# Two-layer macaron transformer trunk with dilated attention, pooling and RMS norms

A Trainium2 kernel in Tile, and a series of changes to it. Each change is traced through the code, then its result is given.

The kernel keeps the activation `x` in SBUF as eight [128, 512] chunks and runs, for each of two layers, `ffn`, `mix` and a second `ffn`, then `finale`. Each weight in `order` is loaded by `load`, split by `divide` into a high and a low F32R part, and used in three matmuls by `mm3` or `values`; `take` hands the weights out in the fixed `order` and prepares them two units ahead. PSUM holds four tags, A to D, of two banks each, and SBUF tags `t4`, `t2` and `t3` have 24, 28 and 8 slots. In `mix`, generators for projections and pooling are advanced between the score, softmax and gather steps of the twelve heads, and the list `later` delays vector work until `flush`. Semaphores follow from the tile accesses, and `tc.manual_schedule()` keeps the written order on each engine.

## The inputs

The reference program's inputs, by name, type and shape:

~~~text
x: float32 [1, 512, 1024]
positions: int32 [1, 512]
ffn1_norm: float32 [2, 1024]
ffn1_w_gate: float32 [2, 1024, 2816]
ffn1_w_up: float32 [2, 1024, 2816]
ffn1_w_down: float32 [2, 2816, 1024]
mix_norm: float32 [2, 1024]
w_in: float32 [2, 1024, 2560]
pool_w: float32 [2, 4, 64, 64]
pool_scale: float32 [2, 256]
w_out: float32 [2, 1024, 1024]
ffn2_norm: float32 [2, 1024]
ffn2_w_gate: float32 [2, 1024, 2816]
ffn2_w_up: float32 [2, 1024, 2816]
ffn2_w_down: float32 [2, 2816, 1024]
final_norm: float32 [1024]
~~~

## The kernel

This version passes the check below.

~~~python
import math
from contextlib import ExitStack
import numpy as np
import concourse.bass as bass
import concourse.tile as tile
from concourse import mybir
from concourse._compat import with_exitstack
F32 = mybir.dt.float32
F32R = mybir.dt.float32r
I32 = mybir.dt.int32
AF = mybir.ActivationFunctionType
ALU = mybir.AluOpType
P = 128
S = 512
D = 1024
DEPTH = 2
KD = D // P
FF = 2816
NF = FF // P
HD = 64
NH = 12
NPAIR = NH // 2
AW = NH * HD
PW = 256
EPS = 1e-6
BIG = -1.0e30
PATTERNS = ((128, 1), (512, 4), (2048, 16))
POOL_WINDOWS = (2, 4, 8, 16)
INV_FREQ = [1.0, 0.1939227432012558, 0.03760603070259094, 0.007292664609849453,
            0.0014142135623842478, 0.00027424818836152554, 5.3182957344688475e-05,
            1.0313385246263351e-05]
GW = S + 3 * P
FG = (((0, 6), (6, 11)), ((11, 17), (17, 22)))
TWO_PI = 2.0 * math.pi
C1 = 6.28125
C2 = float(np.float32(np.int32(round((TWO_PI - C1) * 2.0**21)) / 2.0**21))
C3 = TWO_PI - C1 - C2
MAGIC = 1.5 * 2.0**23
SWAP = [(i + 8 if i < 8 else i - 8 if i < 16 else i) for i in range(32)]
def shape_constants():
    p = np.arange(P)
    x = np.arange(GW)
    delta = np.abs(p[:, None] + 3 * P - x[None, :])
    count = np.zeros(delta.shape, np.int64)
    for window, dil in PATTERNS:
        count += (delta <= window // 2) & (delta % dil == 0)
    bias = np.full(delta.shape, BIG, np.float64)
    bias[count > 0] = 8.0 * np.log(count[count > 0])
    pos = np.arange(S)
    icnt = np.zeros((P, 2, S), np.float32)
    for g, w in enumerate(POOL_WINDOWS):
        lo = np.maximum(pos - w // 2, 0)
        hi = np.minimum(pos + w - 1 - w // 2, S - 1)
        icnt[(g % 2) * 64:(g % 2) * 64 + 64, g // 2, :] = 1.0 / (hi - lo + 1)
    col = np.zeros((P, 2), np.float32)
    for r in range(P):
        d = r % HD
        if d < 16:
            col[r, 0] = INV_FREQ[d % 8]
            col[r, 1] = -1.0 if d < 8 else 1.0
    return bias.astype(np.float32), icnt, col, np.eye(P, dtype=np.float32)
@with_exitstack
def trunk(ctx: ExitStack, tc: tile.TileContext, a: dict):
    nc = tc.nc
    const = ctx.enter_context(tc.tile_pool(name="const", bufs=1))
    sb = ctx.enter_context(tc.tile_pool(name="sb", bufs=1))
    psum = ctx.enter_context(tc.tile_pool(name="psum", bufs=1, space=bass.MemoryType.PSUM))
    NW, NT, WARM = 24, 28, 10
    def t4(shape, dt, name):
        return sb.tile(shape, dt, tag="t4", name=name, bufs=NW)
    def t2(shape, dt, name):
        return sb.tile(shape, dt, tag="t2", name=name, bufs=NT)
    def t3(shape, dt, name):
        return sb.tile(shape, dt, tag="t3", name=name, bufs=8)
    def bank(tag, name):
        return psum.tile([P, S], F32, tag=tag, name=name, bufs=2)
    x = [const.tile([P, S], F32, name=f"x{c}") for c in range(KD)]
    vecs = const.tile([P, a["vecs"].shape[1]], F32, name="vecs")
    ident = const.tile([P, P], F32, name="ident")
    col = const.tile([P, 2], F32, name="col")
    gbias = const.tile([P, GW], F32, name="gbias")
    ones = const.tile([P, 1], F32, name="ones")
    npow = const.tile([P, 4], F32, name="npow")
    cosT = const.tile([P, S], F32, name="cosT")
    sinT = const.tile([P, S], F32, name="sinT")
    def gain(n, c):
        return vecs[:, n * KD + c:n * KD + c + 1]
    def pscale(l, c):
        o = (3 * DEPTH + 1) * KD + 2 * l + c
        return vecs[:, o:o + 1]
    def startup(norm):
        nc.scalar.dma_start(x[0], a["xT"][0])
        load(2)
        nc.gpsimd.dma_start(vecs, a["vecs"])
        nc.vector.memset(ones, 1.0 / D)
        nc.vector.memset(npow, -0.5)
        idle = t2([P, S], F32, "idle")
        nc.gpsimd.memset(idle, 0.0)
        spark = t2([P, S], F32R, "spark")
        nc.scalar.activation(spark, idle, AF.Copy)
        for c in range(1, KD):
            nc.scalar.dma_start(x[c], a["xT"][c])
        load()
        warm = bank("D", "warm")
        for _ in range(WARM):
            nc.tensor.matmul(warm, spark[:, 0:P], spark, start=True, stop=True)
        for c in range(KD):
            norm.scaled(c)
            if c < 2:
                divide(c)
                flush()
            if c == 5:
                divide()
                flush()
    def tables():
        nc.scalar.dma_start(ident, a["ident"])
        nc.scalar.dma_start(col, a["col"])
        nc.scalar.dma_start(gbias, a["bias"])
        pi = t2([P, S], I32, "pos_i")
        pos = a["positions"]
        nc.scalar.dma_start(pi, bass.AP(tensor=pos.tensor, offset=pos.offset, ap=[[0, P], [1, S]]))
        ang = t2([P, S], F32, "ang")
        k = t2([P, S], F32, "kmul")
        nc.vector.tensor_copy(ang, pi)
        nc.vector.tensor_scalar(ang, ang, col[:, 0:1], None, op0=ALU.mult)
        nc.vector.tensor_scalar(k, ang, 1.0 / TWO_PI, MAGIC, op0=ALU.mult, op1=ALU.add)
        nc.vector.tensor_scalar(k, k, MAGIC, None, op0=ALU.subtract)
        for c in (C1, C2, C3):
            nc.vector.scalar_tensor_tensor(ang, k, -c, ang, op0=ALU.mult, op1=ALU.add)
        pif = float(np.float32(3.1415925))
        nc.vector.tensor_scalar(ang, ang, pif, -pif, op0=ALU.min, op1=ALU.max)
        nc.scalar.activation(sinT, ang, AF.Sin)
        nc.scalar.activation(k, ang, AF.Sin, scale=0.5)
        nc.vector.tensor_tensor(k, k, k, op=ALU.mult)
        nc.vector.tensor_scalar(cosT, k, -2.0, 1.0, op0=ALU.mult, op1=ALU.add)
        nc.vector.tensor_scalar(sinT, sinT, col[:, 1:2], None, op0=ALU.mult)
    order = []
    for l in range(DEPTH):
        def ffn_units(i):
            gu = [(("g", i, l, f, s), a[f"gu{i}"][l, f, s], D, t4) for f in range(NF) for s in range(2)]
            dn = [[(("d", i, l, d, f0), a[f"dn{i}"][l, d, :, f0 * P:f1 * P], (f1 - f0) * P, t3)
                   for d in range(KD) for f0, f1 in part] for part in FG]
            n = NF + 2
            return gu[:n] + dn[0] + gu[n:] + dn[1]
        vu = [[(("v", l, hf, g), a["wv"][l, hf, g], 768, t4) for g in range(4)] for hf in range(2)]
        qk = [(("qk", l, p_, s), a["wqk"][l, p_, s], D, t4) for p_ in range(NPAIR) for s in range(2)]
        pu = [(("p", l, c), a["wp"][l, c], D, t4) for c in range(2)]
        wo = [(("o", l, d), a["wo"][l, d], D, t4) for d in range(KD)]
        order += ffn_units(1) + vu[0] + qk[:2] + vu[1] + pu[:1] + qk[2:] + pu[1:] + wo + ffn_units(2)
    raws, parts = [], []
    later = []
    def flush():
        todo = later[:]
        del later[:]
        for f in todo:
            f()
    AHEAD_RAW, AHEAD = 3, 2
    def load(pieces=1):
        key, src, n, mk = order[len(raws)]
        raw = mk([P, n], F32, f"raw{len(raws)}")
        for z in range(pieces):
            o, e = z * n // pieces, (z + 1) * n // pieces
            nc.sync.dma_start(raw[:, o:e], src[:, o:e])
        raws.append(raw)
    def divide(half=None):
        i = len(parts) - 1 if half == 1 else len(parts)
        key, src, n, mk = order[i]
        if half == 1:
            hi, lo = parts[i]
        else:
            hi = mk([P, n], F32R, f"whi{i}")
            lo = mk([P, n], F32R, f"wlo{i}")
            parts.append((hi, lo))
        o, e = (0, n) if half is None else (half * n // 2, (half + 1) * n // 2)
        raw = raws[i]
        nc.scalar.activation(hi[:, o:e], raw[:, o:e], AF.Copy)
        later.append(lambda: nc.vector.tensor_tensor(lo[:, o:e], raw[:, o:e], hi[:, o:e].bitcast(F32),
                                                     op=ALU.subtract))
        if half != 0:
            raws[i] = None
    taken = [0]
    deferring = [False]
    def take(*key):
        i = taken[0]
        assert order[i][0] == key, (order[i][0], key)
        taken[0] += 1
        while len(parts) < min(i + AHEAD + 1, len(order)):
            while len(raws) < min(len(parts) + AHEAD_RAW, len(order)):
                load()
            divide()
            if not deferring[0]:
                flush()
        w, parts[i] = parts[i], None
        return w
    def mm3(ps, w, o, act, start, stop):
        hi, lo = w
        nc.tensor.matmul(ps, hi[:, o:o + P], act[0], start=start, stop=False)
        nc.tensor.matmul(ps, hi[:, o:o + P], act[1], start=False, stop=False)
        nc.tensor.matmul(ps, lo[:, o:o + P], act[0], start=False, stop=stop)
    def planes(t):
        return t[:, 0, :], t[:, 1, :]
    def split(dst, src, scale=None):
        hi, lo = dst
        if scale is None:
            nc.scalar.activation(hi, src, AF.Copy)
            nc.vector.tensor_tensor(lo, src, hi.bitcast(F32), op=ALU.subtract)
        else:
            nc.scalar.activation(hi, src, AF.Copy, scale=scale)
            nc.vector.scalar_tensor_tensor(lo, src, scale, hi.bitcast(F32), op0=ALU.mult, op1=ALU.subtract)
    def split_later(dst, src, then=None):
        hi, lo = dst
        nc.scalar.activation(hi, src, AF.Copy)
        def rest():
            nc.vector.tensor_tensor(lo, src, hi.bitcast(F32), op=ALU.subtract)
            if then is not None:
                then()
        later.append(rest)
    class Norm:
        def __init__(self, n, name):
            self.n, self.name, self.h, self.acc = n, name, [None] * KD, None
            self.order = list(range(KD))
        def scaled(self, c):
            h = planes(t4([P, 2, S], F32R, f"h_{self.name}_{c}"))
            split(h, x[c], gain(self.n, c))
            self.h[c] = h
        def chunk(self, c):
            if self.n is not None:
                self.scaled(c)
            self.square(c)
        def square(self, c):
            sq = t2([P, S], F32, f"sq_{self.name}_{c}")
            nc.scalar.activation(sq, x[c], AF.Square)
            if self.acc is None:
                self.acc = sq
            else:
                nc.vector.tensor_tensor(self.acc, self.acc, sq, op=ALU.add)
        def finish_col(self):
            nm = self.name
            ms = bank("D", f"ms_{nm}")
            for t in range(4):
                nc.tensor.matmul(ms[:, t:t + 1], self.acc[:, t * P:(t + 1) * P], ones,
                                 start=True, stop=True)
            r = const.tile([P, 4], F32, tag="rcol", name=f"rcol_{nm}", bufs=2)
            nc.vector.tensor_scalar(r, ms[:, 0:4], EPS, None, op0=ALU.add)
            nc.gpsimd.tensor_tensor(r, r, npow, op=ALU.pow)
            self.col = r
        def finish_row(self):
            nm = self.name
            rb = bank("D", f"rb_{nm}")
            for t in range(4):
                nc.tensor.transpose(rb[:, t * P:(t + 1) * P], self.col[:, t:t + 1].to_broadcast([P, P]), ident)
            rs = const.tile([P, S], F32, tag="rstd", name=f"rstd_{nm}", bufs=1)
            nc.vector.tensor_copy(rs, rb)
            self.row = rs
    rot = [0]
    def nextbank(name):
        t = "ABC"[rot[0] % 3]
        rot[0] += 1
        return bank(t, name)
    def ffn(which, l, norm, nxt, first=False):
        nm = f"f{which}{l}"
        acts = [None] * NF
        def product(f, s):
            ps = nextbank(f"p{'gu'[s]}_{nm}_{f}")
            w = take("g", which, l, f, s)
            ks = norm.order if f == 0 else range(KD)
            for n, k in enumerate(ks):
                mm3(ps, w, k * P, norm.h[k], n == 0, n == KD - 1)
            return ps
        def activate(f, pg, pu):
            g = t2([P, S], F32, f"gs_{nm}_{f}")
            u = t2([P, S], F32, f"us_{nm}_{f}")
            nc.vector.tensor_tensor(g, pg, norm.row, op=ALU.mult)
            nc.scalar.activation(g, g, AF.Silu)
            nc.vector.tensor_tensor(u, pu, norm.row, op=ALU.mult)
            nc.vector.tensor_tensor(u, u, g, op=ALU.mult)
            act = (t2([P, S], F32R, f"ah_{nm}_{f}"), t2([P, S], F32R, f"al_{nm}_{f}"))
            split(act, u)
            acts[f] = act
        def gate_up(f):
            activate(f, product(f, 0), product(f, 1))
        def gate_up_first():
            pg0 = product(0, 0)
            if first:
                for c in range(KD):
                    norm.square(c)
            else:
                norm.finish_col()
            pu0 = product(0, 1)
            if first:
                norm.finish_col()
                tables()
            pg1 = product(1, 0)
            norm.finish_row()
            activate(0, pg0, pu0)
            activate(1, pg1, product(1, 1))
        def down(d, groups):
            f_first, f_last = groups[0][0], groups[-1][1] - 1
            ps = nextbank(f"pd_{nm}_{d}_{f_first}")
            for (f0, f1) in groups:
                w = take("d", which, l, d, f0)
                for f in range(f0, f1):
                    mm3(ps, w, (f - f0) * P, acts[f], f == f_first, f == f_last)
            nc.vector.scalar_tensor_tensor(x[d], ps, 0.5, x[d], op0=ALU.mult, op1=ALU.add)
        gate_up_first()
        for f in range(2, NF // 2 + 1):
            gate_up(f)
        for d in range(KD):
            down(d, FG[0])
        for f in range(NF // 2 + 1, NF):
            gate_up(f)
        for d in range(KD):
            down(d, FG[1])
            nxt.chunk(d)
    def mix(l, norm, nxt):
        nm = f"m{l}"
        rc = const.tile([P, S], F32, tag="rc", name=f"rc_{nm}")
        rsn = const.tile([P, S], F32, tag="rsn", name=f"rsn_{nm}")
        h = norm.h
        kk, qq, vv = {}, {}, {}
        y = [None] * KD
        yh = [None] * KD
        def values(half):
            tags = "AABB"
            ps = [bank(tags[t], f"pv_{nm}_{half}_{t}") for t in range(4)]
            for g in range(4):
                hi, lo = take("v", l, half, g)
                for t in range(4):
                    for k in (2 * g, 2 * g + 1):
                        o = (k % 2) * 384
                        for n, (p_, q_) in enumerate(((0, hi), (0, lo), (1, hi))):
                            nc.tensor.matmul(ps[t][:, :384], h[k][p_][:, t * P:(t + 1) * P], q_[:, o:o + 384],
                                             start=(k == 0 and n == 0), stop=(k == KD - 1 and n == 2))
                if g < 3:
                    yield
            if half == 0:
                norm.finish_col()
            for t in range(4):
                yield "tail"
                v = t3([P, 6, 2, HD], F32R, f"v_{nm}_{half}_{t}")
                src = ps[t][:, :384].rearrange("p (h d) -> p h d", d=HD)
                rcol = norm.col[:, t:t + 1]
                nc.scalar.activation(v[:, :, 0, :], src, AF.Copy, scale=rcol)
                nc.vector.scalar_tensor_tensor(v[:, :, 1, :], src, rcol, v[:, :, 0, :].bitcast(F32),
                                               op0=ALU.mult, op1=ALU.subtract)
                vv[half, t] = v
        def project(w, ps):
            for k in range(KD):
                mm3(ps, w, k * P, h[k], k == 0, k == KD - 1)
                if k % 2 and k < KD - 1:
                    yield
        def qk(pr, s, before=None, tag="A"):
            name = f"{'qk'[s]}_{nm}_{pr}"
            ps = bank(tag, f"pp_{name}")
            yield from project(take("qk", l, pr, s), ps)
            if before is not None:
                before()
                yield "tail"
            t = t2([P, S], F32, f"ra_{name}")
            sh = t2([P, S], F32, f"rb_{name}")
            nc.vector.tensor_tensor(t, ps, rc, op=ALU.mult)
            nc.vector.stream_shuffle(sh, ps, SWAP)
            nc.gpsimd.tensor_tensor(sh, sh, rsn, op=ALU.mult)
            nc.gpsimd.tensor_tensor(t, t, sh, op=ALU.add)
            hl = t4([P, 2, S], F32R, f"hl_{name}")
            yield "tail"
            yield
            def stacks():
                for j in range(2):
                    hd = 2 * pr + j
                    src = hl[j * HD:(j + 1) * HD].bitcast(F32)
                    if s == 0:
                        st = t4([P, 2, S], F32R, f"qq_{nm}_{hd}")
                        nc.sync.dma_start(st[0:HD].bitcast(F32), src)
                        nc.sync.dma_start(st[HD:P].bitcast(F32), src)
                        qq[hd] = st
                    else:
                        st = t2([P, S], F32R, f"kk_{nm}_{hd}")
                        nc.sync.dma_start(st[0:HD].bitcast(F32), src[:, 0, :])
                        nc.sync.dma_start(st[HD:P].bitcast(F32), src[:, 1, :])
                        kk[hd] = st
            split_later(planes(hl), t, stacks)
        den, nmx, ex, pp, po, rden = {}, {}, {}, {}, {}, {}
        def scores(hd, it):
            name = f"{nm}_{hd}"
            if it == 0:
                den[hd] = const.tile([P, 4], F32, tag="den", name=f"den_{name}", bufs=3)
                nmx[hd] = const.tile([P, 4], F32, tag="nmx", name=f"nmx_{name}", bufs=3)
                ex[hd] = []
            ps = bank("B", f"ps_{name}_{it}")
            for z in range(2):
                nc.tensor.matmul(ps, qq[hd][:, z, it * P:(it + 1) * P], kk[hd], start=(z == 0), stop=(z == 1))
            e = t2([P, S], F32, f"e_{name}_{it}")
            o = (3 - it) * P
            nc.vector.tensor_tensor_reduce(e, ps, gbias[:, o:o + S], -0.125, 3.0e38,
                                           ALU.add, ALU.min, nmx[hd][:, it:it + 1])
            nc.scalar.activation(e, e, AF.Exp, bias=nmx[hd][:, it:it + 1], scale=-1.0,
                                 accum_out=den[hd][:, it:it + 1])
            ex[hd].append(e)
        def weigh(hd, jt):
            name = f"{nm}_{hd}"
            pt = bank("C", f"pt_{name}_{jt}")
            for it in range(4):
                nc.tensor.transpose(pt[:, it * P:(it + 1) * P], ex[hd][it][:, jt * P:(jt + 1) * P], ident)
            t = (t2([P, S], F32R, f"ph_{name}_{jt}"), t2([P, S], F32R, f"pl_{name}_{jt}"))
            split_later(t, pt)
            pp[hd, jt] = t
            if jt == 3:
                pr, j = divmod(hd, 2)
                if j == 0:
                    rden[pr] = t2([P, 4, 2, HD], F32, f"rden_{nm}_{pr}")
                r = const.tile([P, 4], F32, tag="rd", name=f"rd_{name}", bufs=2)
                nc.vector.reciprocal(r, den[hd])
                nc.vector.tensor_copy(rden[pr][:, :, j, :], r.unsqueeze(2).to_broadcast([P, 4, HD]))
        def gather(hd, jt):
            if jt == 0:
                po[hd] = bank("D", f"po_{nm}_{hd}")
            v, (ph, pl) = vv[hd // 6, jt], pp.pop((hd, jt))
            wide = lambda: nc.tensor.matmul(po[hd], v[:, hd % 6].rearrange("p z d -> p (z d)"), ph,
                                            start=(jt == 0), stop=(jt == 3))
            if jt < 3:
                wide()
            nc.tensor.matmul(po[hd][0:HD], v[:, hd % 6, 0, :], pl, start=False, stop=False)
            if jt == 3:
                wide()
                combine(hd)
        def combine(hd):
            pr, j = divmod(hd, 2)
            name = f"{nm}_{hd}"
            if j == 0:
                y[2 + pr] = t2([P, S], F32, f"y_{nm}_{pr}")
            y0 = y[2 + pr]
            tl = t2([P, S], F32, f"tl_{name}")
            nc.scalar.activation(tl[0:HD], po[hd][HD:P], AF.Copy)
            later.append(lambda: nc.vector.tensor_tensor(y0[j * HD:(j + 1) * HD], po[hd][0:HD], tl[0:HD],
                                                         op=ALU.add))
        def normalise(pr):
            rd = bank("D", f"rdt_{nm}_{pr}")
            for it in range(4):
                nc.tensor.transpose(rd[:, it * P:(it + 1) * P], rden[pr][:, it].rearrange("p j d -> p (j d)"), ident)
            later.append(lambda: nc.vector.tensor_tensor(y[2 + pr], y[2 + pr], rd, op=ALU.mult))
        def prepare(c):
            if c in (1, 6, 7):
                yh[c] = (t2([P, S], F32R, f"yhh_{nm}_{c}"), t2([P, S], F32R, f"yhl_{nm}_{c}"))
            else:
                yh[c] = planes(t4([P, 2, S], F32R, f"yh_{nm}_{c}"))
            split_later(yh[c], y[c])
        def pool(c, tag="A"):
            name = f"pool_{nm}_{c}"
            ps = bank(tag, f"pp_{name}")
            yield from project(take("p", l, c), ps)
            W = S + 16
            v = t4([P, W], F32, f"v_{name}")
            nc.gpsimd.memset(v[:, 0:8], 0.0)
            nc.gpsimd.memset(v[:, S + 8:W], 0.0)
            nc.vector.tensor_tensor(v[:, 8:S + 8], ps, norm.row, op=ALU.mult)
            ic = t2([P, S], F32, f"ic_{name}")
            nc.sync.dma_start(ic, a["icnt"][:, c])
            raw = t2([P, P], F32, f"pwr_{name}")
            nc.gpsimd.memset(raw, 0.0)
            for g in range(2):
                nc.sync.dma_start(raw[g * 64:(g + 1) * 64, g * 64:(g + 1) * 64], a["pool_w"][l, 2 * c + g])
            s = t4([P, W], F32, f"s_{name}")
            r = t4([P, W], F32, f"r_{name}")
            add = lambda o, i, sh, lo, n: nc.gpsimd.tensor_tensor(
                o[:, lo:lo + n], i[:, lo - sh[0]:lo - sh[0] + n], i[:, lo + sh[1]:lo + sh[1] + n], op=ALU.add)
            add(s, v, (1, 0), 1, W - 1)
            if c == 0:
                add(r, s, (1, 1), 8, S)
                first, second = s, r
            else:
                add(r, s, (1, 1), 2, W - 3)
                add(s, r, (2, 2), 4, W - 7)
                add(r, s, (4, 4), 8, S)
                first, second = s, r
            yield "tail"
            yield
            yield
            yield
            m = t2([P, S], F32, f"m_{name}")
            nc.vector.tensor_tensor(m[0:64], first[0:64, 8:S + 8], ic[0:64], op=ALU.mult)
            nc.vector.tensor_tensor(m[64:P], second[64:P, 8:S + 8], ic[64:P], op=ALU.mult)
            nc.vector.tensor_tensor(m, m, v[:, 8:S + 8], op=ALU.subtract)
            pw = (t2([P, P], F32R, f"pwh_{name}"), t2([P, P], F32R, f"pwl_{name}"))
            split_later(pw, raw)
            yield
            d = (t2([P, S], F32R, f"dh_{name}"), t2([P, S], F32R, f"dl_{name}"))
            split_later(d, m)
            yield
            yield
            po_ = bank("D", f"po_{name}")
            mm3(po_, pw, 0, d, True, True)
            yc = t2([P, S], F32, f"y_{name}")
            nc.scalar.activation(yc, po_, AF.Copy, scale=pscale(l, c))
            y[c] = yc
        wo, pso = {}, {}
        def out(d, ks):
            if d not in wo:
                wo[d] = take("o", l, d)
                pso[d] = bank("AABBCCAA"[d], f"po_{nm}_{d}")
            for k in ks:
                mm3(pso[d], wo[d], k * P, yh[k], k == 0, k == 7)
        def residual(d):
            nc.vector.tensor_tensor(x[d], pso[d], x[d], op=ALU.add)
            nxt.chunk(d)
        live = []
        def advance():
            said = []
            for g in list(live):
                said.append(next(g, "end"))
                if said[-1] == "end":
                    live.remove(g)
            return said
        def run(gen):
            live.append(gen)
            while True:
                flush()
                if advance()[-1] is not None:
                    break
        def scaled_tables():
            norm.finish_row()
            nc.vector.tensor_tensor(rc, cosT, norm.row, op=ALU.mult)
            nc.vector.tensor_tensor(rsn, sinT, norm.row, op=ALU.mult)
        deferring[0] = True
        run(values(0))
        run(qk(0, 0, before=scaled_tables, tag="C"))
        run(qk(0, 1, tag="C"))
        run(values(1))
        run(pool(0, tag="C"))
        run(qk(1, 0, tag="C"))
        fill = [qk(1, 1)]
        for p_ in range(2, NPAIR):
            fill += [qk(p_, 0), qk(p_, 1)]
        fill += [pool(1)]
        plan = {(9, 1): (0,), (9, 2): (2,), (9, 3): (3,), (10, 0): (4,), (10, 2): (5,), (12, 0): (1,), (12, 2): (6,)}
        work = {(10, 0): ((0, (0, 2)),), (10, 1): ((1, (0, 2)),), (10, 2): ((0, (3, 4)),), (10, 3): ((1, (3, 4)),),
                (11, 1): ((0, (5,)),), (11, 3): ((1, (5,)),),
                (12, 0): ((2, (0, 2, 3)),), (12, 1): ((2, (4, 5)), (0, (1,))),
                (12, 2): ((3, (0, 2, 3)),), (12, 3): ((3, (4, 5, 1)),)}
        for s in range(NH + 1):
            if s < len(fill):
                live.append(fill[s])
            for q in range(4):
                if s < NH:
                    scores(s, q)
                flush()
                if q < 2 and s > 1:
                    gather(s - 2, q + 2)
                if q == 0 and s >= 4 and s % 2 == 0:
                    normalise((s - 4) // 2)
                for c in plan.get((s, q), ()):
                    prepare(c)
                for d, ks in work.get((s, q), ()):
                    out(d, ks)
                advance()
                if s > 0:
                    weigh(s - 1, q)
                    if q > 1:
                        gather(s - 1, q - 2)
        assert not live
        flush()
        gather(NH - 1, 2)
        out(0, (6,))
        out(1, (1, 6))
        gather(NH - 1, 3)
        flush()
        normalise(NPAIR - 1)
        flush()
        prepare(7)
        flush()
        out(2, (1, 6))
        out(3, (6,))
        out(4, (0, 2, 3, 4, 5, 1, 6))
        deferring[0] = False
        flush()
        nxt.order = [0, 5, 1, 6, 2, 7, 3, 4]
        for d in nxt.order:
            out(d, (7,) if d < 5 else (0, 2, 3, 4, 5, 1, 6, 7))
            residual(d)
    def finale(norm):
        tok = [bank("ABCD"[i // 2], f"tok{i}") for i in range(6)]
        gx = [None] * KD
        def turn(c):
            for t in range(3):
                nc.tensor.transpose(tok[2 * t + c // 4][:, c % 4 * P:(c % 4 + 1) * P], gx[c][:, t * P:(t + 1) * P], ident)
        for c in range(KD):
            gx[c] = t2([P, S], F32, f"gx{c}")
            nc.scalar.activation(gx[c], x[c], AF.Copy, scale=gain(3 * DEPTH, c))
            turn(c)
        norm.finish_col()
        tok += [bank("ABCD"[i // 2], f"tok{i}") for i in range(6, 8)]
        for c in range(KD):
            nc.tensor.transpose(tok[6 + c // 4][:, c % 4 * P:(c % 4 + 1) * P], gx[c][:, 3 * P:], ident)
        for i in range(8):
            t, e = divmod(i, 2)
            o = t2([P, S], F32, f"o{i}")
            scale = norm.col[:, t:t + 1]
            if e == 0:
                nc.scalar.activation(o, tok[i], AF.Copy, scale=scale)
                nc.scalar.dma_start(a["out"][t, :, :S], o)
            else:
                nc.vector.tensor_scalar(o, tok[i], scale, None, op0=ALU.mult)
                nc.sync.dma_start(a["out"][t, :, S:], o)
    norms = [[Norm(3 * l + i, f"n{l}{i}") for i in range(3)] for l in range(DEPTH)]
    last = Norm(None, "nf")
    with tc.manual_schedule():
        startup(norms[0][0])
        for l in range(DEPTH):
            n1, n2, n3 = norms[l]
            ffn(1, l, n1, n2, l == 0)
            mix(l, n2, n3)
            ffn(2, l, n3, norms[l + 1][0] if l + 1 < DEPTH else last)
        finale(last)
def kernel(**inputs):
    import concourse.bacc as bacc
    from concourse.bass_utils import run_bass_kernel_spmd
    v = {k: np.asarray(t) for k, t in inputs.items()}
    L = DEPTH
    arrays = {}
    def tiles(w, m=P):
        l, k, n = w.shape
        return w.reshape(l, k // P, P, n // m, m).transpose(0, 3, 2, 1, 4)
    arrays["xT"] = v["x"][0].T.reshape(KD, P, S)
    arrays["positions"] = v["positions"]
    for i in (1, 2):
        g, u = tiles(v[f"ffn{i}_w_gate"]), tiles(v[f"ffn{i}_w_up"])
        arrays[f"gu{i}"] = np.stack([g, u], axis=2).reshape(L, NF, 2, P, D)
        arrays[f"dn{i}"] = tiles(v[f"ffn{i}_w_down"]).reshape(L, KD, P, FF)
    w = v["w_in"]
    arrays["wp"] = tiles(w[:, :, :PW]).reshape(L, 2, P, D)
    q = tiles(w[:, :, PW:PW + AW]).reshape(L, NPAIR, P, D)
    k = tiles(w[:, :, PW + AW:PW + 2 * AW]).reshape(L, NPAIR, P, D)
    arrays["wqk"] = np.stack([q, k], axis=2)
    wv = tiles(w[:, :, PW + 2 * AW:], 384)
    arrays["wv"] = wv.reshape(L, 2, P, 4, 2 * 384).transpose(0, 1, 3, 2, 4)
    arrays["wo"] = tiles(v["w_out"]).reshape(L, KD, P, D)
    arrays["pool_w"] = v["pool_w"]
    rows = []
    for l in range(L):
        rows += [v["ffn1_norm"][l], v["mix_norm"][l], v["ffn2_norm"][l]]
    rows.append(v["final_norm"])
    gains = np.concatenate(rows).reshape(-1, P).T
    ps = v["pool_scale"].reshape(-1, P).T
    arrays["vecs"] = np.concatenate([gains, ps], axis=1)
    arrays["bias"], arrays["icnt"], arrays["col"], arrays["ident"] = shape_constants()
    nc = bacc.Bacc("TRN2", target_bir_lowering=False, num_devices=1)
    feed, args = {}, {}
    for name, t in arrays.items():
        t = np.ascontiguousarray(t)
        feed[f"in_{name}"] = t
        args[name] = nc.dram_tensor(f"in_{name}", t.shape, mybir.dt.from_np(t.dtype), kind="ExternalInput").ap()
    args["out"] = nc.dram_tensor("out", (S // P, P, D), F32, kind="ExternalOutput").ap()
    with tile.TileContext(nc) as tc:
        trunk(tc, args)
    r = run_bass_kernel_spmd(nc, [feed], core_ids=[0])
    return np.asarray(r.results[0]["out"]).reshape(1, S, D)
~~~

## The check

Each version is built for the chip and then run in the instruction-level simulator with its race detector on. The run must end, and the outputs must be finite and agree with the reference within bounds. A version can fail by a data race (a PSUM bank conflict among them), a semaphore race, a deadlock, NaN or inf, wrong values, a read of memory that it has not written, or a refusal by the build. The simulator fills memory that was never written with NaN and refuses most reads of bytes that still belong to an earlier tile. Tile gives a tile its slot at its first write; tiles of one tag take their slots in the order in which the code first writes them, while other ready work may be reordered; a deadlock over slots is found when the kernel is built.

## Change 1, to the kernel above

~~~diff
--- before.py
+++ after.py
@@ -561,14 +561,14 @@
         flush()
         gather(NH - 1, 2)
         out(0, (6,))
-        out(1, (1, 6))
+        out(1, (6,))
         gather(NH - 1, 3)
         flush()
         normalise(NPAIR - 1)
         flush()
         prepare(7)
         flush()
-        out(2, (1, 6))
+        out(2, (6,))
         out(3, (6,))
         out(4, (0, 2, 3, 4, 5, 1, 6))
         deferring[0] = False
~~~

The change drops `k = 1` from the late calls `out(1, (1, 6))` and `out(2, (1, 6))`, leaving `(6,)` in each. Two things are to be checked: whether `pso[1]` and `pso[2]` each still receive all eight chunks of `yh` exactly once across `work` and the later `out` calls, and whether each accumulation still opens at `k == 0` and closes at `k == 7`.

`work` gives output 1 the chunks `(0, 2)`, `(3, 4)` and `(5,)`, and output 2 the chunks `(0, 2, 3)` and `(4, 5)`. The late calls now add `(6,)` to each, and the loop over `nxt.order` adds `(7,)`, since both indices are below 5. Each list is therefore 0, 2, 3, 4, 5, 6, 7, which is seven chunks of eight. `yh[1]`, which `pool(1)` and `prepare(1)` produce, meets neither `wo[1]` nor `wo[2]`. Outputs 0 and 3 still take k = 1 at `(12, 1)` and `(12, 3)`.

`out` passes `k == 0` as start and `k == 7` as stop. Both lists begin with 0 and end with 7, and a [P, S] F32 tile fills one 2 KiB bank, so no other group's start reaches these sums. The accumulations open and close properly, and nothing marks the absent term.

`residual(1)` and `residual(2)` then add short sums to `x[1]` and `x[2]`, features 128 to 383, in both layers. Every later norm and `ffn` reads them, so the kernel's result is wrong.

Verdict: it gives wrong values.

Result: the version gave wrong values.

~~~text
output 0 (1, 512, 1024): relative error 4.921e-01 (under 2e-2 is asked for); farthest at (0, 175, 330): -4.03912353515625 for 4.433210372924805
~~~

## Change 2, to the kernel above

~~~diff
--- before.py
+++ after.py
@@ -497,7 +497,7 @@
         def out(d, ks):
             if d not in wo:
                 wo[d] = take("o", l, d)
-                pso[d] = bank("AABBCCAA"[d], f"po_{nm}_{d}")
+                pso[d] = bank("AABBC"[d], f"po_{nm}_{d}") if d < 5 else nextbank(f"po_{nm}_{d}")
             for k in ks:
                 mm3(pso[d], wo[d], k * P, yh[k], k == 0, k == 7)
         def residual(d):
@@ -561,14 +561,14 @@
         flush()
         gather(NH - 1, 2)
         out(0, (6,))
-        out(1, (1, 6))
+        out(1, (6,))
         gather(NH - 1, 3)
         flush()
         normalise(NPAIR - 1)
         flush()
         prepare(7)
         flush()
-        out(2, (1, 6))
+        out(2, (6,))
         out(3, (6,))
         out(4, (0, 2, 3, 4, 5, 1, 6))
         deferring[0] = False
~~~

The change takes the banks of `pso[5]` to `pso[7]` from `nextbank` and shortens the late `out` calls for outputs 1 and 2 to `(6,)`. Two things are to be checked: whether each of `pso[5]` to `pso[7]` can get its slot without a `residual` that comes after its own `out`, and whether `pso[1]` and `pso[2]` sum every chunk of `yh` once.

`nextbank` returns `"ABC"[rot[0] % 3]`. Before the first `mix`, `ffn` has called it 44 times in `product` and 16 times in `down`, so the count stands at 60. `nxt.order` is `[0, 5, 1, 6, 2, 7, 3, 4]`, which gives `pso[5]` tag A, `pso[6]` tag B and `pso[7]` tag C. `residual(0)` stands before `out(5, ...)`, so A has a slot to give.

Tag B has two slots, held by `pso[2]` since `(12, 0)` and `pso[3]` since `(12, 2)`. One returns only after `residual(2)` or `residual(3)`, and these need the k = 7 matmuls of their outputs. Under `tc.manual_schedule()` those matmuls stand behind the ones of `out(6, ...)` on the tensor engine. So `pso[6]` waits for `residual(2)`, which waits for `out(2, (7,))`, which waits behind `pso[6]`. The circle is closed.

Outputs 1 and 2 collect 0, 2, 3, 4, 5, 6, 7 and lack k = 1. That second fault would spoil sums only when they run; the slot circle already stops the build.

Verdict: it deadlocks.

Result: the version deadlocked.

~~~text
DeadlockException: Deadlock detected!
Tile po_m0_6_4759 (needed by I-4760, InstMatmult from kernel.py::197) is waiting for a slot of tag 'B' of pool 'psum' (bufs=2); all of that tag's slots are held by po_m0_2_4538, po_m0_3_4592.
If the tiles on a line above must be live at the same time, raise bufs= for their tag or give some of them another tag.
  line 653, in kernel: with tile.TileContext(nc) as tc:
~~~

## Change 3, to the kernel above

~~~diff
--- before.py
+++ after.py
@@ -497,7 +497,7 @@
         def out(d, ks):
             if d not in wo:
                 wo[d] = take("o", l, d)
-                pso[d] = bank("AABBCCAA"[d], f"po_{nm}_{d}")
+                pso[d] = bank("AABBC"[d], f"po_{nm}_{d}") if d < 5 else nextbank(f"po_{nm}_{d}")
             for k in ks:
                 mm3(pso[d], wo[d], k * P, yh[k], k == 0, k == 7)
         def residual(d):
~~~

The change takes the banks of `pso[5]`, `pso[6]` and `pso[7]` from the `nextbank` rotation instead of fixed tags. Two things are to be checked: whether each of these tiles can get its slot without a `residual` that `nxt.order` places after its own `out`, and whether the rotation handed on to the next `ffn` gives `product` banks whose readers are already issued.

The loop at the end of `mix` visits 0, 5, 1, 6, 2, 7, 3, 4, and calls `residual(d)` straight after each `out`. The preceding `ffn` made 44 `product` and 16 `down` calls to `nextbank`; 60 leaves remainder 0, so `pso[5]`, `pso[6]` and `pso[7]` draw A, B and C. For A, `residual(0)` has already freed `pso[0]`. For C, only `pso[4]` is live, which leaves one of two slots.

For B, `pso[2]` and `pso[3]` are both open, and their residuals come fifth and seventh while `out(6, ...)` comes fourth. The Trainium skill's page "PSUM — Partial Sum Buffer" states that matmuls start in program order. The first matmul into `pso[6]` needs a B slot; the slot needs `residual(2)`; that needs the k = 7 matmuls of `pso[2]`, queued behind the first matmul. None of the three can go first.

The rotation would leave at 63, so `product` would draw A, B, C, A, after all eight residuals are issued. That place holds, but the build deadlocks in `mix` before it matters.

Verdict: it deadlocks.

Result: the version deadlocked.

~~~text
DeadlockException: Deadlock detected!
Tile po_m0_6_4765 (needed by I-4766, InstMatmult from kernel.py::197) is waiting for a slot of tag 'B' of pool 'psum' (bufs=2); all of that tag's slots are held by po_m0_2_4538, po_m0_3_4592.
If the tiles on a line above must be live at the same time, raise bufs= for their tag or give some of them another tag.
  line 653, in kernel: with tile.TileContext(nc) as tc:
~~~

## Change 4, to the kernel above

~~~diff
--- before.py
+++ after.py
@@ -65,7 +65,7 @@
     const = ctx.enter_context(tc.tile_pool(name="const", bufs=1))
     sb = ctx.enter_context(tc.tile_pool(name="sb", bufs=1))
     psum = ctx.enter_context(tc.tile_pool(name="psum", bufs=1, space=bass.MemoryType.PSUM))
-    NW, NT, WARM = 24, 28, 10
+    NW, NT = 24, 28
     def t4(shape, dt, name):
         return sb.tile(shape, dt, tag="t4", name=name, bufs=NW)
     def t2(shape, dt, name):
@@ -90,35 +90,24 @@
         return vecs[:, o:o + 1]
     def startup(norm):
         nc.scalar.dma_start(x[0], a["xT"][0])
-        load(2)
+        load()
         nc.gpsimd.dma_start(vecs, a["vecs"])
+        for c in range(1, KD):
+            (nc.scalar if c % 2 else nc.sync).dma_start(x[c], a["xT"][c])
         nc.vector.memset(ones, 1.0 / D)
         nc.vector.memset(npow, -0.5)
-        idle = t2([P, S], F32, "idle")
-        nc.gpsimd.memset(idle, 0.0)
-        spark = t2([P, S], F32R, "spark")
-        nc.scalar.activation(spark, idle, AF.Copy)
+        norm.scaled(0)
+        divide()
+        flush()
         for c in range(1, KD):
-            nc.scalar.dma_start(x[c], a["xT"][c])
-        load()
-        warm = bank("D", "warm")
-        for _ in range(WARM):
-            nc.tensor.matmul(warm, spark[:, 0:P], spark, start=True, stop=True)
-        for c in range(KD):
             norm.scaled(c)
-            if c < 2:
-                divide(c)
-                flush()
-            if c == 5:
-                divide()
-                flush()
     def tables():
-        nc.scalar.dma_start(ident, a["ident"])
-        nc.scalar.dma_start(col, a["col"])
-        nc.scalar.dma_start(gbias, a["bias"])
+        nc.gpsimd.dma_start(ident, a["ident"])
+        nc.gpsimd.dma_start(col, a["col"])
+        nc.gpsimd.dma_start(gbias, a["bias"])
         pi = t2([P, S], I32, "pos_i")
         pos = a["positions"]
-        nc.scalar.dma_start(pi, bass.AP(tensor=pos.tensor, offset=pos.offset, ap=[[0, P], [1, S]]))
+        nc.gpsimd.dma_start(pi, bass.AP(tensor=pos.tensor, offset=pos.offset, ap=[[0, P], [1, S]]))
         ang = t2([P, S], F32, "ang")
         k = t2([P, S], F32, "kmul")
         nc.vector.tensor_copy(ang, pi)
~~~

The change removes the warm-up matmuls, prepares only one weight in `startup`, spreads the `x` loads over two queues, and moves the `tables` loads to `nc.gpsimd`. Two things are to be checked: whether `take` loads and divides every weight that `startup` no longer prepares before `mm3` reads it, and whether `ident`, `col`, `gbias` and `pi` can land before their readers without a circular wait.

`startup` now calls `load()` and `divide()` once, so `raws` and `parts` have length 1, and its `flush()` issues the low part of unit 0. The first `take` has i = 0 and loops until `parts` has 3 entries. Inside, `raws` is filled to `len(parts) + 3` before each `divide()`, so units 1 and 2 always have a raw tile, and `flush()` follows each because `deferring[0]` is False. All this precedes the return to `mm3`. Five raw tiles, three pairs and eight `h` chunks make 19 of the 24 `t4` slots. `scaled(0)` and the loop from 1 cover all eight chunks.

`tables()` is called after `norm.finish_col()`, so its `nc.gpsimd` loads stand behind the `ALU.pow` there. That operation depends on `ms`, the squares and `x`, all written earlier in the code, and on none of the four tables. The readers, among them `finish_row`, the vector lines of `tables` and `scores`, come later and wait for the loads. `ident`, `col` and `gbias` own their `const` slots, and `pi` joins at most ten other tiles in the 28 of `t2`. No wait points backwards.

Verdict: it passes the check.

Result: the version passed the check.

## Change 5, to the kernel above

~~~diff
--- before.py
+++ after.py
@@ -108,10 +108,9 @@
             norm.scaled(c)
             if c < 2:
                 divide(c)
-                flush()
             if c == 5:
                 divide()
-                flush()
+            flush()
     def tables():
         nc.scalar.dma_start(ident, a["ident"])
         nc.scalar.dma_start(col, a["col"])
@@ -179,7 +178,6 @@
         if half != 0:
             raws[i] = None
     taken = [0]
-    deferring = [False]
     def take(*key):
         i = taken[0]
         assert order[i][0] == key, (order[i][0], key)
@@ -188,8 +186,6 @@
             while len(raws) < min(len(parts) + AHEAD_RAW, len(order)):
                 load()
             divide()
-            if not deferring[0]:
-                flush()
         w, parts[i] = parts[i], None
         return w
     def mm3(ps, w, o, act, start, stop):
@@ -262,6 +258,7 @@
         acts = [None] * NF
         def product(f, s):
             ps = nextbank(f"p{'gu'[s]}_{nm}_{f}")
+            flush()
             w = take("g", which, l, f, s)
             ks = norm.order if f == 0 else range(KD)
             for n, k in enumerate(ks):
@@ -284,6 +281,7 @@
             if first:
                 for c in range(KD):
                     norm.square(c)
+                    flush()
             else:
                 norm.finish_col()
             pu0 = product(0, 1)
@@ -298,10 +296,12 @@
             f_first, f_last = groups[0][0], groups[-1][1] - 1
             ps = nextbank(f"pd_{nm}_{d}_{f_first}")
             for (f0, f1) in groups:
+                flush()
                 w = take("d", which, l, d, f0)
                 for f in range(f0, f1):
                     mm3(ps, w, (f - f0) * P, acts[f], f == f_first, f == f_last)
             nc.vector.scalar_tensor_tensor(x[d], ps, 0.5, x[d], op0=ALU.mult, op1=ALU.add)
+            flush()
         gate_up_first()
         for f in range(2, NF // 2 + 1):
             gate_up(f)
@@ -312,6 +312,9 @@
         for d in range(KD):
             down(d, FG[1])
             nxt.chunk(d)
+            if nxt.n is None:
+                final_gain(d)
+        flush()
     def mix(l, norm, nxt):
         nm = f"m{l}"
         rc = const.tile([P, S], F32, tag="rc", name=f"rc_{nm}")
@@ -364,7 +367,8 @@
             nc.gpsimd.tensor_tensor(t, t, sh, op=ALU.add)
             hl = t4([P, 2, S], F32R, f"hl_{name}")
             yield "tail"
-            yield
+            if (pr, s) != (NPAIR - 1, 1):
+                yield
             def stacks():
                 for j in range(2):
                     hd = 2 * pr + j
@@ -477,6 +481,7 @@
             yield
             yield
             yield
+            yield
             m = t2([P, S], F32, f"m_{name}")
             nc.vector.tensor_tensor(m[0:64], first[0:64, 8:S + 8], ic[0:64], op=ALU.mult)
             nc.vector.tensor_tensor(m[64:P], second[64:P, 8:S + 8], ic[64:P], op=ALU.mult)
@@ -502,6 +507,7 @@
                 mm3(pso[d], wo[d], k * P, yh[k], k == 0, k == 7)
         def residual(d):
             nc.vector.tensor_tensor(x[d], pso[d], x[d], op=ALU.add)
+            flush()
             nxt.chunk(d)
         live = []
         def advance():
@@ -521,7 +527,6 @@
             norm.finish_row()
             nc.vector.tensor_tensor(rc, cosT, norm.row, op=ALU.mult)
             nc.vector.tensor_tensor(rsn, sinT, norm.row, op=ALU.mult)
-        deferring[0] = True
         run(values(0))
         run(qk(0, 0, before=scaled_tables, tag="C"))
         run(qk(0, 1, tag="C"))
@@ -571,36 +576,37 @@
         out(2, (1, 6))
         out(3, (6,))
         out(4, (0, 2, 3, 4, 5, 1, 6))
-        deferring[0] = False
-        flush()
         nxt.order = [0, 5, 1, 6, 2, 7, 3, 4]
         for d in nxt.order:
             out(d, (7,) if d < 5 else (0, 2, 3, 4, 5, 1, 6, 7))
             residual(d)
+        flush()
+    gx = [None] * KD
+    def final_gain(c):
+        gx[c] = t4([P, S], F32, f"gx{c}")
+        nc.scalar.activation(gx[c], x[c], AF.Copy, scale=gain(3 * DEPTH, c))
     def finale(norm):
-        tok = [bank("ABCD"[i // 2], f"tok{i}") for i in range(6)]
-        gx = [None] * KD
-        def turn(c):
-            for t in range(3):
-                nc.tensor.transpose(tok[2 * t + c // 4][:, c % 4 * P:(c % 4 + 1) * P], gx[c][:, t * P:(t + 1) * P], ident)
-        for c in range(KD):
-            gx[c] = t2([P, S], F32, f"gx{c}")
-            nc.scalar.activation(gx[c], x[c], AF.Copy, scale=gain(3 * DEPTH, c))
-            turn(c)
+        tok = [bank("ABCD"[i % 4], f"tok{i}") for i in range(7)] + [None]
+        def turn(c, t):
+            nc.tensor.transpose(tok[2 * t + c // 4][:, c % 4 * P:(c % 4 + 1) * P], gx[c][:, t * P:(t + 1) * P], ident)
+        for c in range(KD - 1):
+            for t in range(4 if c < 4 else 3):
+                turn(c, t)
         norm.finish_col()
-        tok += [bank("ABCD"[i // 2], f"tok{i}") for i in range(6, 8)]
-        for c in range(KD):
-            nc.tensor.transpose(tok[6 + c // 4][:, c % 4 * P:(c % 4 + 1) * P], gx[c][:, 3 * P:], ident)
+        for t in range(3):
+            turn(KD - 1, t)
+        tok[7] = bank("D", "tok7")
+        for c in range(4, KD):
+            turn(c, 3)
         for i in range(8):
             t, e = divmod(i, 2)
             o = t2([P, S], F32, f"o{i}")
             scale = norm.col[:, t:t + 1]
             if e == 0:
                 nc.scalar.activation(o, tok[i], AF.Copy, scale=scale)
-                nc.scalar.dma_start(a["out"][t, :, :S], o)
             else:
                 nc.vector.tensor_scalar(o, tok[i], scale, None, op0=ALU.mult)
-                nc.sync.dma_start(a["out"][t, :, S:], o)
+            nc.sync.dma_start(a["out"][t, :, e * S:(e + 1) * S], o)
     norms = [[Norm(3 * l + i, f"n{l}{i}") for i in range(3)] for l in range(DEPTH)]
     last = Norm(None, "nf")
     with tc.manual_schedule():
~~~

The change replaces the flush inside `take` with explicit `flush()` calls, shifts yields in `qk` and `pool`, and moves the final gain into `ffn` with reordered `finale` banks. Two things are to be checked: whether every deferred `lo` is written before the `mm3` that reads it, and whether `tok3`, `ms_nf` and `tok7` can share the two slots of tag `D`.

`take` for unit i divides unit i + 2 and appends its low part to `later`. `product` and `down` call `flush()` before every `take`, so that part is written before unit i + 1 is taken. In `mix`, `run` and the (s, q) loop flush before each `advance`, with at most one `take` between flushes. At the tail, `out(4, ...)` defers the low part of `wo[6]`, which `residual(0)` flushes; that of `wo[7]` goes out in `residual(5)`. The longer `pool(1)` splits `d` at `(11, 1)`, flushes it at `(11, 2)` and runs `mm3` at `(11, 3)`, still before `prepare(1)` at `(12, 0)`. `qk(5, 1)` stacks its keys at `(9, 1)`, before head 10 is scored.

`tok3` is first written by `turn(4, 1)` and keeps one slot of D. `finish_col` writes `ms_nf` into the other, and the vector addition into `r` is its only reader. `tok7` is first written after that, by `turn(4, 3)`, and takes the slot `ms_nf` leaves. That addition needs only matmuls issued earlier. The turns total 16 + 9 + 3 + 4 = 32, each quarter of each chunk once. The eight `gx` tiles enter `t4` after the last gate matmuls, when no `h` chunk or gate weight is still needed.

Verdict: it passes the check.

Result: the version passed the check.

## Change 6, on top of change 5

~~~diff
--- before.py
+++ after.py
@@ -213,29 +213,36 @@
         later.append(rest)
     class Norm:
         def __init__(self, n, name):
-            self.n, self.name, self.h, self.acc = n, name, [None] * KD, None
+            self.n, self.name, self.h, self.seen = n, name, [None] * KD, 0
             self.order = list(range(KD))
         def scaled(self, c):
-            h = planes(t4([P, 2, S], F32R, f"h_{self.name}_{c}"))
-            split(h, x[c], gain(self.n, c))
-            self.h[c] = h
+            hi, lo = planes(t4([P, 2, S], F32R, f"h_{self.name}_{c}"))
+            g = gain(self.n, c)
+            nc.scalar.activation(hi, x[c], AF.Copy, scale=g)
+            later.append(lambda: nc.vector.scalar_tensor_tensor(lo, x[c], g, hi.bitcast(F32),
+                                                                op0=ALU.mult, op1=ALU.subtract))
+            self.h[c] = (hi, lo)
+        def square(self, c):
+            sq = t2([P, S], F32, f"sq_{self.name}_{c}")
+            nc.scalar.activation(sq, x[c], AF.Square)
+            self.seen += 1
+            if self.seen == 1:
+                self.sums = [sq]
+            elif self.seen == KD:
+                self.sums.append(sq)
+            else:
+                acc = self.sums[0]
+                later.append(lambda: nc.vector.tensor_tensor(acc, acc, sq, op=ALU.add))
         def chunk(self, c):
             if self.n is not None:
                 self.scaled(c)
             self.square(c)
-        def square(self, c):
-            sq = t2([P, S], F32, f"sq_{self.name}_{c}")
-            nc.scalar.activation(sq, x[c], AF.Square)
-            if self.acc is None:
-                self.acc = sq
-            else:
-                nc.vector.tensor_tensor(self.acc, self.acc, sq, op=ALU.add)
         def finish_col(self):
             nm = self.name
             ms = bank("D", f"ms_{nm}")
             for t in range(4):
-                nc.tensor.matmul(ms[:, t:t + 1], self.acc[:, t * P:(t + 1) * P], ones,
-                                 start=True, stop=True)
+                for i, part in enumerate(self.sums):
+                    nc.tensor.matmul(ms[:, t:t + 1], part[:, t * P:(t + 1) * P], ones, start=i == 0, stop=i == 1)
             r = const.tile([P, 4], F32, tag="rcol", name=f"rcol_{nm}", bufs=2)
             nc.vector.tensor_scalar(r, ms[:, 0:4], EPS, None, op0=ALU.add)
             nc.gpsimd.tensor_tensor(r, r, npow, op=ALU.pow)
@@ -444,10 +451,7 @@
                 nc.tensor.transpose(rd[:, it * P:(it + 1) * P], rden[pr][:, it].rearrange("p j d -> p (j d)"), ident)
             later.append(lambda: nc.vector.tensor_tensor(y[2 + pr], y[2 + pr], rd, op=ALU.mult))
         def prepare(c):
-            if c in (1, 6, 7):
-                yh[c] = (t2([P, S], F32R, f"yhh_{nm}_{c}"), t2([P, S], F32R, f"yhl_{nm}_{c}"))
-            else:
-                yh[c] = planes(t4([P, 2, S], F32R, f"yh_{nm}_{c}"))
+            yh[c] = planes(t4([P, 2, S], F32R, f"yh_{nm}_{c}"))
             split_later(yh[c], y[c])
         def pool(c, tag="A"):
             name = f"pool_{nm}_{c}"
@@ -480,8 +484,6 @@
             yield "tail"
             yield
             yield
-            yield
-            yield
             m = t2([P, S], F32, f"m_{name}")
             nc.vector.tensor_tensor(m[0:64], first[0:64, 8:S + 8], ic[0:64], op=ALU.mult)
             nc.vector.tensor_tensor(m[64:P], second[64:P, 8:S + 8], ic[64:P], op=ALU.mult)
@@ -502,7 +504,7 @@
         def out(d, ks):
             if d not in wo:
                 wo[d] = take("o", l, d)
-                pso[d] = bank("AABBCCAA"[d], f"po_{nm}_{d}")
+                pso[d] = bank("AABBC"[d], f"po_{nm}_{d}") if d < 5 else nextbank(f"po_{nm}_{d}")
             for k in ks:
                 mm3(pso[d], wo[d], k * P, yh[k], k == 0, k == 7)
         def residual(d):
~~~

The change defers the `Norm` subtractions and sums, adds the last square in `finish_col`, moves all `yh` to `t4`, shortens the `pool` wait, and rotates late `pso` banks. Two things are to be checked: whether `pso[5]` to `pso[7]` get slots without a `residual` issued after their own `out`, and whether `t4`'s 24 slots suffice for every `yh` beside the live weights.

`rot[0]` is 60 when the first `mix` starts, from 44 `product` and 16 `down` calls, so `pso[5]`, `pso[6]` and `pso[7]` draw tags A, B and C. Tag B's two slots belong to `pso[2]` and `pso[3]`. `nxt.order` places `out(6, ...)` before `out(2, (7,))` and `out(3, (7,))`. `pso[6]` therefore needs `residual(2)` to free a slot, `residual(2)` needs the last matmuls of `pso[2]`, and those stand behind the first matmul of `pso[6]` on the tensor engine. This circle closes by itself.

With every `yh` in `t4`, the same `out(6, ...)` finds eight `yh`, three `h` chunks of the next norm (0, 5, 1), five weight pairs for outputs 2, 3, 4, 6 and 7, and, with the one that its own `take` loads, three raw tiles: 8 + 3 + 10 + 3 = 24. Its `take` divides the first gate weight, whose high part is a 25th tile. The next slots due are the pair of `wo[6]`, released when the matmuls of `out(6, ...)` finish. Those matmuls wait for B, so the scalar engine stops in `divide` as well, and the build deadlocks.

Verdict: it deadlocks.

Result: the version deadlocked.

~~~text
DeadlockException: Deadlock detected!
Tile po_m0_6_4765 (needed by I-4766, InstMatmult from kernel.py::193) is waiting for a slot of tag 'B' of pool 'psum' (bufs=2); all of that tag's slots are held by po_m0_2_4543, po_m0_3_4596.
Tile whi106_4762 (needed by I-4764, InstActivation from kernel.py::175) is waiting for a slot of tag 't4' of pool 'sb' (bufs=24); all of that tag's slots are held by h_n02_0_4709, h_n02_1_4756, h_n02_5_4746, raw106_4677, raw107_4713, raw108_4760, whi100_4318, whi101_4353, whi102_4540, whi104_4679, whi105_4715, wlo100_4319, wlo101_4354, wlo102_4541, wlo104_4680, wlo105_4716, yh_m0_0_4207, yh_m0_1_4536, yh_m0_2_4232, yh_m0_3_4259, yh_m0_4_4314, yh_m0_5_4380, yh_m0_6_4589, yh_m0_7_4665.
If the tiles on a line above must be live at the same time, raise bufs= for their tag or give some of them another tag.
[cut]
~~~
